# A change to a kernel

A Trainium2 kernel in raw Bass. Each change is traced through the code before it is run; then its result is given, and at the end why.

## The inputs

From the reference program:

~~~python
D_MODEL = 1024
BATCH = 1
SEQ = 1024
DEPTH = 2
SC_GROUPS = 8
SC_GROUP_DIM = 64
SC_WIDTH = SC_GROUPS * SC_GROUP_DIM
CONV_WIDTH = 3
ATT_HEADS = 8
HEAD_DIM = 64
IDX_HEADS = 4
IDX_DIM = 64
TOPK_MAX = 256
Q_BLOCK = 128
ROT_DIM = HEAD_DIM // 4
ROPE_THETA = 500000.0
IDX_SCALE = (IDX_HEADS * IDX_DIM) ** -0.5
ATT_SCALE = HEAD_DIM ** -0.5
SG_GROUPS = 8
SG_GROUP_DIM = 64
SG_WIDTH = SG_GROUPS * SG_GROUP_DIM
SG_CHUNK = 128
GLA_HEADS = 4
GLA_DK = 64
GLA_DV = 128
GLA_RANK = 16
GLA_CHUNK = 64
GATE_NORMALIZER = 16.0
D_FF = 2816
EPS = 1e-6
LN_EPS = 1e-5
N_EVEN = (DEPTH + 1) // 2
N_ODD = DEPTH // 2
EVEN_SIZES = (3 * SC_WIDTH, ATT_HEADS * HEAD_DIM, HEAD_DIM, HEAD_DIM, IDX_HEADS * IDX_DIM, IDX_DIM, IDX_HEADS)
EVEN_COLS = int(sum(EVEN_SIZES))
EVEN_SPLIT = tuple(int(c) for c in np.cumsum(EVEN_SIZES)[:-1])
EVEN_MIX = SC_WIDTH + ATT_HEADS * HEAD_DIM
ODD_COLS = int(sum(ODD_SIZES))
ODD_SPLIT = tuple(int(c) for c in np.cumsum(ODD_SIZES)[:-1])
def setup_inputs(seed: int = 0) -> dict:
    key = jax.random.key(seed)
    ks = iter(jax.random.split(key, 32))
    def nrm(shape, scale):
        return jax.random.normal(next(ks), shape, jnp.float32) * scale
    def gain(shape):
        return 1.0 + nrm(shape, 0.1)
    x = nrm((BATCH, SEQ, D_MODEL), 1.0)
    offsets = jax.random.randint(next(ks), (BATCH, 1), 0, 1024, dtype=jnp.int32)
    positions = jnp.arange(SEQ, dtype=jnp.int32)[None, :] + offsets
    return {
        'x': x,
        'positions': positions,
        'ev_norm': gain((N_EVEN, D_MODEL)),
        'ev_w_in': nrm((N_EVEN, D_MODEL, EVEN_COLS), D_MODEL ** -0.5),
        'sc_conv_w': nrm((N_EVEN, CONV_WIDTH, SC_WIDTH), CONV_WIDTH ** -0.5),
        'q_norm': gain((N_EVEN, HEAD_DIM)),
        'k_norm': gain((N_EVEN, HEAD_DIM)),
        'ev_w_out': nrm((N_EVEN, EVEN_MIX, D_MODEL), EVEN_MIX ** -0.5),
        'od_norm': gain((N_ODD, D_MODEL)),
        'od_w_in': nrm((N_ODD, D_MODEL, ODD_COLS), D_MODEL ** -0.5),
        'sg_ln_g': gain((N_ODD, SG_WIDTH)),
        'sg_ln_b': nrm((N_ODD, SG_WIDTH), 0.1),
        'sg_w': nrm((N_ODD, SG_GROUPS, SG_CHUNK, SG_CHUNK), SG_CHUNK ** -0.5),
        'sg_b': gain((N_ODD, SG_GROUPS, SG_CHUNK)),
        'gla_w_gate': nrm((N_ODD, GLA_RANK, GLA_HEADS * GLA_DK), GLA_RANK ** -0.5),
        'gla_b_gate': nrm((N_ODD, GLA_HEADS * GLA_DK), 0.1),
        'gla_o_norm': gain((N_ODD, GLA_DV)),
        'od_w_out': nrm((N_ODD, ODD_MIX, D_MODEL), ODD_MIX ** -0.5),
        'ffn_norm': gain((DEPTH, D_MODEL)),
        'ffn_w_up': nrm((DEPTH, D_MODEL, 2 * D_FF), D_MODEL ** -0.5),
        'ffn_conv_w': nrm((DEPTH, CONV_WIDTH, 2 * D_FF), CONV_WIDTH ** -0.5),
        'ffn_conv_b': nrm((DEPTH, 2 * D_FF), 0.01),
        'ffn_w_down': nrm((DEPTH, D_FF, D_MODEL), D_FF ** -0.5),
    }
def setup_inputs(seed=0):
    import zlib
    import numpy as np
    out = dict(_drawn_inputs(seed))
    spreads = {}
    factors = {'q_norm': 5.163, 'k_norm': 4.957, 'gla_b_gate': 4.522, 'ffn_conv_b': 6.054}
    for name, (base, spread) in spreads.items():
        noise = np.random.default_rng([zlib.crc32(name.encode()), seed]).standard_normal(out[name].shape)
        drawn = base * np.exp(spread * noise) if base else spread * noise
        out[name] = __import__('jax').numpy.asarray(drawn.astype(out[name].dtype))
    for name, factor in factors.items():
        out[name] = (out[name] * factor).astype(out[name].dtype)
    return out
~~~

## The kernel

This version passes the check below. Parts that the changes do not touch are left out, as marked.

~~~python
from contextlib import ExitStack
import concourse.bass as bass
from concourse import mybir
F32 = mybir.dt.float32
F16 = mybir.dt.float16
I32 = mybir.dt.int32
U8 = mybir.dt.uint8
ALU = mybir.AluOpType
ACT = mybir.ActivationFunctionType
AX_X = mybir.AxisListType.X
P = 128
D = 1024
T = 1024
KT = D // P
NB = T // P
HALF = 512
W_SCALE = 256.0
W_UNSCALE = 1.0 / W_SCALE
# ... lines 19 to 21 left out
HEADS, HD = 8, 64
# ... lines 23 to 35 left out
LEVELS = 6
RECT_STEPS = 4
HEAD_PAIR = (1, 0, 3, 2)
GATE_NORM = 16.0
D_FF = 2816
FT = D_FF // P
# ... lines 42 to 56 left out
VEC_AT = {}
# ... lines 58 to 63 left out
def build(nc, t, out):
    ctx = ExitStack()
    with ctx:
# ... lines 67 to 70 left out
        ps = ctx.enter_context(nc.psum_tensor("ps", [P, 8, HALF], F32))
        def pair(i):
            return ps[:, 2 * i:2 * i + 2, :].rearrange("p a b -> p (a b)")
        xT = sb("xT", [P, KT, T])
        h_hi = sb("h_hi", [P, KT, T], F16)
        h_lo = sb("h_lo", [P, KT, T], F16)
        stage = sb("stage", [P, 2, 1024])
        w_scaled = sb("w_scaled", [P, 1024])
# ... lines 79 to 89 left out
        A_WORDS, A_FRONT = 23584, 2560
        arena_all = sb("arena", [P, A_FRONT + A_WORDS])
        arena = arena_all[:, A_FRONT:]
        def view(at, shape, dt=F32):
            n = 1
            for s in shape:
                n *= s
            words = n if dt == F32 or dt == I32 else n // 2
            assert -A_FRONT <= at and at + words <= A_WORDS, (at, words)
            v = arena_all[:, A_FRONT + at:A_FRONT + at + words]
            if dt != F32:
                v = v.bitcast(dt)
            if len(shape) == 2:
                v = v.rearrange("p (a b) -> p a b", b=shape[1])
            elif len(shape) == 3:
                v = v.rearrange("p (a b c) -> p a b c", b=shape[1], c=shape[2])
            return v
# ... lines 107 to 163 left out
                signs.append(sign_row[:, _at:_at + P * (_b + 1)])
        class Rows:
            def __init__(self, rows):
                self.rows = rows
# ... lines 168 to 175 stand in the diff
        top_hi, top_lo = view(8192, [3, 4, HALF], F16), view(8192 + 3072, [3, 4, HALF], F16)
        set_hi, set_lo = ([{nk: view(14336 + 3584 * s + 1792 * part, [7, nk * P], F16) for nk in (2, 3, 4)} for s in range(2)]
                          for part in range(2))
        def sums_b(nk):
            return view(21504, [2, nk * P])
        p1_kept, u2_kept, u3_kept = view(22528, [HALF]), view(23040, [HALF]), stat[:, 1, 0:HALF]
# ... lines 182 to 225 left out
        w_parts, w_split, unit_done = sem("w_parts"), sem("w_split"), sem("unit_done")
# ... lines 227 to 237 left out
        gate_low, GATE_LOW0 = gain_made, 2
# ... lines 239 to 247 left out
        x_added = sem("x_added")
        X0 = 32
        su_landed, su_scaled, su_sum, su_read, p1_copied, t_made, t_hi, t_low = x_landed
        mask_step, MASK_STEPS = sem("mask_step"), 4 + 2 * LEVELS
        prod_done, cross_step, su_hi, su_split = sem("prod_done"), sem("cross_step"), sem("su_hi"), sem("su_split")
        low_made, LOW0 = tw_hi_made, KT
        kept, t_sum, BEFORE = x_turned, x_evict, 2 * NB
        su_read_up = mask_step
        tap2_done, conv_step, conv_done = sem("tap2_done"), sem("conv_step"), sem("conv_done")
        silu_done, hid_f, hid_hi_done, hid_done = sem("silu_done"), sem("hid_f"), sem("hid_hi_done"), sem("hid_done")
# ... lines 258 to 279 left out
        go_done, go_sq, go_rms, go_step, go_f, go_silu, go_hi, go_mix = (
            sem("go_done"), sem("go_sq"), sem("go_rms"), sem("go_step"), sem("go_f"),
            sem("go_silu"), sem("go_hi"), sem("go_mix"))
# ... lines 283 to 292 stand in the diff
            nu += count
            nr += ring
        WOVEN = [("down", 0), ("down", 1), ("tm", 0), ("down", 2), ("tm", 1), ("down", 3), ("tm", 2), ("down", 4), ("tm", 3),
# ... lines 296 to 299 left out
        GROUPS = [(0, 6), (6, 6), (12, 4), (16, 6)]
        LAST = GROUPS[-1][0]
        PAIRS = KT // 2
        P1, P6, P5, P7, P2, P4, P3 = range(1, 8)
        U2, U3, C22, C21, C12 = range(1, 6)
        A11, A12, A22, S1, S3, S2, S4 = range(7)
        B11, T1, B21, B22, T2, T3, T4 = range(7)
        EV_AT = 0
        DOWN_AT = {(layer, g): 10 + layer * (20 + 8 * (len(GROUPS) - 1)) + 8 * g for layer in range(2) for g in range(len(GROUPS))}
        OD_AT = DOWN_AT[0, len(GROUPS) - 1] + 10
# ... lines 310 to 324 stand in the diff
            return f < LAST
        def late(f):
            return 0 < f < LAST and f == GROUPS[group_of(f)][0]
        def tiles_of(p):
# ... lines 329 to 340 stand in the diff
            return BEFORE + 3 * (layer * LAST // 2 + f // 2) + {B11: 1, T1: 2, B21: 3}[op]
        def low_at(layer, f, op):
            return LOW0 + 2 * (layer * LAST // 2 + f // 2) + {B21: 1, T2: 2}[op]
        def highs_of(f):
            if not blocked(f):
                return ["all"]
            if late(f):
                return [B11]
            return [B21, T2, T3, T4] if f % 2 else [B11, T1]
        hid_high_at = {}
        for _layer in range(2):
# ... lines 352 to 384 stand in the diff
            return p - 1
        def diag_at(p, b, hh):
            at = 2 * (NB * p + b) + hh
# ... lines 388 to 398 left out
        def col_unit(w, c0):
            return w.rearrange("(k p) c -> p k c", p=P)[:, :, bass.ds(c0, P)]
        def k_of(ap, n):
            return ap.rearrange("p (k m) -> p k m", m=P)[:, 0:n, :]
# ... lines 403 to 440 left out
        def _(sp):
# ... lines 442 to 470 left out
            sp.wait_ge(w_split, KT)
            def stream(name, units_in_body, bodies, src):
                with sp.Fori(0, bodies) as i:
                    for u in range(units_in_body):
                        n = unit0[name] + u + i * units_in_body
                        ap, nk = src(i, u)
                        sp.wait_ge(w_split, n - 1)
                        sp.sem_inc(sp_passed, 1)
                        load(ap, u % 2, k_of(stage[:, u % 2, :], nk))
            def ffn_stream(layer):
                up, down = t["ffn_w_up"][layer], t["ffn_w_down"][layer]
# ... lines 482 to 507 stand in the diff
                down_u0 = unit0[f"down{layer}c"]
                if layer == 0:
                    for n, (kind, i) in enumerate(WOVEN, unit0["down0c_and_tm"]):
                        row = stage[:, n % 2, :]
                        sp.wait_ge(w_split, n - 1)
# ... lines 513 to 544 left out
        def _(pool):
# ... lines 546 to 620 left out
            def norm_lows(n, m0=0, m1=2 * KT):
                for m in range(m0, m1):
                    hf, k = divmod(m, KT)
                    if low_by_pool(n, k):
                        pool.wait_ge(hhi_ready, 16 * n + m + 1)
                        cols = slice(hf * HALF, (hf + 1) * HALF)
                        nc.gpsimd.tensor_tensor(h_lo[:, k, cols], h_f32(n, m), h_hi[:, k, cols],
                                                ALU.subtract).then_inc(h_ready_pool, 1)
            def su_first(layer, p):
                j, nk = cross_of(layer, p), tiles_of(p)
                gate, up = (halves(p, raw_of(p, u)) for u in range(2))
                sums_a = w_scaled[:, 0:2 * nk * P].rearrange("p (s i c) -> p s i c", s=2, c=P)
                hi, lo = (by_tile(a[su_of(layer, p) % 2][nk]) for a in (set_hi, set_lo))
                pool.wait_ge(su_scaled, X0 + su_of(layer, p) + 1)
                if p == 0:
# ... lines 636 to 642 stand in the diff
                G.tensor_tensor(lo[:, A22, :], up[:, 1, :], hi[:, A22, :], ALU.subtract).then_inc(su_read_up, 1)
            def su_second(layer, p):
                j, nk = cross_of(layer, p), tiles_of(p)
                gate = halves(p, raw_of(p, 0))
                sums_a = w_scaled[:, 0:2 * nk * P].rearrange("p (s i c) -> p s i c", s=2, c=P)
                sums = by_tile(sums_b(nk))
                hi, lo = (by_tile(a[su_of(layer, p) % 2][nk]) for a in (set_hi, set_lo))
                pool.wait_ge(su_sum, X0 + 4 * j + 1)
                G.tensor_tensor(sums[:, 0, :], sums_a[:, 0, :], gate[:, 0, :], ALU.subtract).then_inc(su_sum, 1)
                pool.wait_ge(su_sum, X0 + 4 * j + 3)
                G.tensor_tensor(sums[:, 1, :], gate[:, 1, :], sums[:, 0, :], ALU.subtract).then_inc(su_sum, 1)
                G.tensor_tensor(lo[:, A11:A12 + 1, :], gate, hi[:, A11:A12 + 1, :], ALU.subtract).then_inc(su_read, 1)
            def su_low_sums(layer, p):
                nk = tiles_of(p)
                sums_a = w_scaled[:, 0:2 * nk * P].rearrange("p (s c) -> p s c", s=2)
                hi, lo = (a[su_of(layer, p) % 2][nk] for a in (set_hi, set_lo))
                pool.wait_ge(su_hi, hi_count(layer, p))
                pool.wait_ge(su_sum, X0 + 4 * cross_of(layer, p) + 4)
# ... lines 661 to 672 stand in the diff
                hi, lo = (top_hi[:, op], top_lo[:, op]) if op < 3 else (b_of(h_hi, 0, 1), b_of(h_lo, 0, 1))
                G.tensor_tensor(lo, src, hi, ALU.subtract).then_inc(t_low, 1)
            def split_woven(down_words):
                for n, (kind, i) in enumerate(WOVEN, unit0["down0c_and_tm"]):
                    s, u = n % 2, i % 2
                    if (kind, i) == ("tm", 0):
                        pool.wait_ge(prod_done, 7 * cross_of(1, 0))
                        pool.wait_ge(cross_step, 5 * cross_of(1, 0))
# ... lines 681 to 691 left out
                    else:
                        words = down_words if kind == "down" else KT * P
                        late = kind == "down" and i >= 6
                        hi, lo = (tail_hi[u], tail_lo[u]) if late else (w_hi[:, u, 0:words], w_lo[:, u, 0:words])
                        ring = None if late else ring0["down0c"] + (i if kind == "down" else 6 + i)
                        split(n, s, stage[:, s, 0:words], w_scaled[:, 0:words], hi, lo, ring)
            def ffn_split(layer):
                split_up(layer)
                norm_lows(1 + 2 * layer, 0, KT)
# ... lines 701 to 711 stand in the diff
                su_low_sums(layer, 1)
# ... lines 713 to 719 stand in the diff
                if layer == 0:
                    split_woven(nf * P)
                    return
                for m in range(KT):
                    split_ring(unit0["down1c"] + m, m, nf * P, ring0["down1c"] + m)
            for i, k in enumerate(TW_BY_POOL):
# ... lines 726 to 728 left out
                nc.gpsimd.tensor_scalar(w_scaled[:, 0:EV_TM], tw_raw[k], W_SCALE, 1.0, ALU.mult, ALU.mult).then_inc(w_parts, 2)
# ... lines 730 to 783 left out
        def _(pe):
# ... lines 785 to 852 left out
            def tail_units(base, nk, weights, hi, lo, k0, pairs, split_at, between):
                for hf in range(2):
                    for mi in range(2):
# ... lines 856 to 858 left out
                        for k in range(nk):
                            wh, wl = (w[mi][:, k * P:(k + 1) * P] for w in weights)
# ... lines 861 to 867 left out
            def turns_out(t0, t1):
                for t in range(t0, t1):
                    b, g = TURNS_OUT[t]
                    if t in (0, 12):
                        pe.wait_ge(x_added, 2 + X_ALL - (2 if t == 0 else 0))
                    if 4 <= t < 12:
                        pe.wait_ge((out_act, out_dve)[t % 2], (t - 4) // 2 + 1)
                    for j in range(4):
                        k = 4 * g + j
# ... lines 877 to 899 stand in the diff
                    name, p0, early = f"down{layer}c", 2 * bank_set(f0 + nf - 2), 10 - nf
                    def part(m, k0, k1):
                        for k in range(k0, k1):
                            if m == 0 and k in (0, nf - 2, nf - 1):
                                pe.wait_ge(hid_done, 2 + FT * layer + f0 + {0: nf - 2, nf - 2: nf - 1, nf - 1: nf}[k])
                            wh, wl = (k_of(w[:, m, :], 8)[:, k, :] for w in (w_hi, w_lo))
# ... lines 906 to 922 left out
                    with pe.Fori(0, 2) as i:
                        for mi in range(2):
                            pe.wait_ge(x_added, i * 2 + (at + 3 + mi))
                            pe.wait_ge(w_split, i * (2 * step) + (ready + (2 + mi) * step))
                            three_pass(mi, nf, hid_hi, hid_lo, 0, pair(p0 + mi), True, True).then_inc(unit_done, 1)
# ... lines 928 to 930 left out
                                   {(1, 0, 3): lambda: norm_sums(2, 0), (1, 1, 1): lambda: spread(2, 0)})
                    else:
                        tail_units(at, nf, [[w[:, mi, :] for mi in range(2)] for w in (w_hi, w_lo)], hid_hi, hid_lo, 0,
# ... lines 934 to 958 stand in the diff
                        for k in range(nk):
                            wh, wl = (a[s][nk][:, w, k * P:(k + 1) * P] for a in (set_hi, set_lo))
                            for pss, (left, b) in enumerate(((wh, b_hi), (wh, b_lo), (wl, b_hi))):
                                last = mm(ps[:, bank, :], left, b[:, k, :], start=(fresh and k == 0 and pss == 0),
                                          stop=(k == nk - 1 and pss == 2), skip_group_check=True)
                        last.then_inc(prod_done, 1)
                    f = tile_of(p - 2)
                    if f is not None:
                        pe.wait_ge(hid_f, FT * layer + f + 1)
# ... lines 968 to 1346 left out
        def _(act):
# ... lines 1348 to 1356 left out
                A(work[:, 2 + b % 2, :], x_tok[:, b, :], ACT.Square, accum_out=rms8[:, b:b + 1]).then_inc(sq_ready, 1)
            def su_scale(layer, p):
                q = su_of(layer, p)
# ... lines 1360 to 1385 stand in the diff
                A(hi[:, A22, :], up[:, 1, :], ACT.Copy).then_inc(su_hi, 1)
            def su_hi_sums(layer, p):
                j, nk = cross_of(layer, p), tiles_of(p)
                hi = set_hi[su_of(layer, p) % 2][nk]
                act.wait_ge(su_sum, X0 + 4 * j + 2)
                A(hi[:, S1:S3 + 1, :], w_scaled[:, 0:2 * nk * P].rearrange("p (s c) -> p s c", s=2), ACT.Copy)
                act.wait_ge(su_sum, X0 + 4 * j + 4)
                A(hi[:, S2:S4 + 1, :], sums_b(nk), ACT.Copy).then_inc(su_hi, 1)
# ... lines 1394 to 1547 left out
                        evict(b - 1, None)
            evict(NB - 1, None)
            def residual_squares(base, n):
# ... lines 1551 to 1580 stand in the diff
                    act.wait_ge(conv_done, 2 * (c0 + f) + 6)
                    A(pair(2 * bank_set(f)), work[:, 2 * bank_set(f), :], ACT.Silu).then_inc(silu_done, 1)
                def high(f, op, src, two=False):
                    dst = hid_two(f, 0, op) if two else hid_block(f, 0, op)
                    A(dst, src, ACT.Copy).then_inc(hid_hi_done, 1)
                def keep(row, half, src):
                    A(work[:, row, half * HALF:(half + 1) * HALF], src, ACT.Copy).then_inc(kept, 1)
                def highs(f):
                    x, z, y, v = (4 * bank_set(f) + b for b in range(4))
                    act.wait_ge(hid_f, c0 + f + 1)
                    if not blocked(f):
                        A(hid_hi.rows[f - LAST], pair(2 * bank_set(f) + 1), ACT.Copy).then_inc(hid_hi_done, 1)
                    elif f % 2 == 0:
                        keep(0, 0, ps[:, y, :])
                        if not late(f):
                            high(f, B11, ps[:, y, :])
                        act.wait_ge(t_sum, t_at(layer, f, T1))
                        if not late(f):
# ... lines 1599 to 1606 stand in the diff
                        for op, bank in ((T2, z), (T3, v), (T4, z)):
                            act.wait_ge(t_sum, t_at(layer, f, op))
                            high(f, op, ps[:, bank, :])
                def late_high(f):
                    act.wait_ge(prod_done, 7 * (cross_of(layer, ITEMS.index(("up", f + 1)) - 1) + 1))
                    act.wait_ge(kept, kept_at(layer, f, T1))
                    high(f, B11, work[:, 0, :].rearrange("p (a c) -> p a c", a=2), two=True)
                def keep_p1(p):
                    j = cross_of(layer, p)
# ... lines 1616 to 1635 stand in the diff
                    if p and before is not None:
                        tap2(before, 0)
                    if p + 1 < NI:
                        su_hi_raw(layer, p + 1)
# ... lines 1640 to 1800 left out
        def _(dve):
# ... lines 1802 to 2212 left out
            def ffn(layer):
                norm(1 + 2 * layer, VEC_AT["ffn_norm"] + 8 * layer, ("ev_out", "od_out")[layer], ((0, 1), HEAD_PAIR)[layer])
                c0 = FT * layer
                n11, n21, n12, n22 = (plain_h[:, at:at + 4, :] for at in (0, 4, 8, 12))
# ... lines 2217 to 2230 stand in the diff
                    if j or step > U2:
                        dve.wait_ge(cross_step, 5 * j + step - 1)
                    out_, a, b = {U2: (u2_kept, p1_kept, y), U3: (u3_kept, u2_kept, w), C22: (w, u3_kept, z),
# ... lines 2234 to 2241 stand in the diff
                            t0, tap = 2 - j, f + (2 * j + g) * FT
                            V.scalar_tensor_tensor(out=acc[:, t0:], in0=y[:, 0:T - t0], scalar=fvec[:, layer, tap:tap + 1],
                                                   in1=acc[:, t0:], op0=ALU.mult,
                                                   op1=ALU.add).then_inc(conv_step if j else conv_done, 1)
                            if j:
                                dve.wait_ge(conv_step, n + 1)
                def hidden(f):
                    s = bank_set(f)
                    dve.wait_ge(silu_done, c0 + f + 1)
                    dve.wait_ge(conv_done, 2 * (c0 + f) + 6)
# ... lines 2252 to 2262 left out
                def sums(f, op):
                    x, z, y, v = (ps[:, 4 * bank_set(f) + b, :] for b in range(4))
                    first, t1 = (work[:, 0, half * HALF:(half + 1) * HALF] for half in range(2))
                    out_, a, b, needs = {T1: (v, v, first, (kept, kept_at(layer, f, B11))), T2: (z, v, t1, (kept, kept_at(layer, f, T1))),
# ... lines 2267 to 2271 left out
                def chain_begin(f):
                    hidden(f)
                    if not blocked(f):
                        return
                    sums(f, T2 if f % 2 else T1)
                def chain_end(f):
                    at = 4 * bank_set(f)
                    x, z, y, v = (ps[:, at + b, :] for b in range(4))
                    if not blocked(f):
                        dve.wait_ge(hid_hi_done, hid_high_at[layer, f, "all"])
                        V.tensor_tensor(hid_lo.rows[f - LAST], pair(2 * bank_set(f) + 1), hid_hi.rows[f - LAST],
                                        ALU.subtract).then_inc(hid_done, 1)
                    elif f % 2:
                        low(f, B21, ps[:, at + 2:at + 4, :], two=True)
                        dve.wait_ge(hid_hi_done, hid_high_at[layer, f, T2])
                        dve.wait_ge(low_made, low_at(layer, f, B21))
                        sums(f, T3)
                        low(f, T2, z)
                        dve.wait_ge(t_sum, t_at(layer, f, T3))
                        dve.wait_ge(low_made, low_at(layer, f, T2))
                        sums(f, T4)
                        low(f, T3, v)
                        low(f, T4, z, last=True)
                    elif not late(f):
                        low(f, B11, y)
                        dve.wait_ge(kept, kept_at(layer, f, T1))
                        low(f, T1, v, last=True)
                def late_low(f):
                    low(f, B11, work[:, 0, :].rearrange("p (a c) -> p a c", a=2), last=True, two=True)
                def add_tiles(p, u):
                    _, g, i = ITEMS[p]
# ... lines 2303 to 2329 stand in the diff
                    cross(p, C12)
                    if f is None:
                        add_tiles(p, 0)
# ... lines 2333 to 2542 left out
~~~

## The check

Each version is built for the chip and then run in the instruction-level simulator with its race detector on. The run must end, and the outputs must be finite and agree with the reference within bounds. A version can fail by a data race, a semaphore race, a deadlock, NaN or inf, wrong values, a read of memory that it has not written, or a refusal by the build. The simulator fills memory that was never written with NaN and refuses most reads of bytes that still belong to an earlier tile.

## Change 1, to the kernel above

~~~diff
--- before.py
+++ after.py
@@ -168,8 +168,7 @@
             def __getitem__(self, at):
                 _, k, cols = at
                 return self.rows[k][:, cols]
-        def block_at(c, nk, n=1):
-            return view(-A_FRONT + c * nk * (HALF // 2), [n, nk, HALF], F16)
+        gated = view(-A_FRONT, [3, 14, HALF], F16)
         hid_hi = Rows([view(4608 + 512 * k, [T], F16) for k in range(6)])
         hid_lo = Rows([view(7680 if k == 0 else 1536 + 512 * k, [T], F16) for k in range(6)])
         plain_h = view(0, [2 * KT, HALF])
@@ -283,10 +282,10 @@
         sections = []
         unit0, ring0 = {}, {}
         nu = nr = 0
-        order = [("ev_tm", 8, 0), ("ev_sc", 12, 12), ("ev_out_a", 8, 8), ("ev_out", 8, 10), ("up0", 2, 2), ("plain0", 0, 2),
+        order = [("ev_tm", 8, 0), ("ev_sc", 12, 12), ("ev_out_a", 8, 8), ("ev_out", 8, 10), ("up0", 2, 2), ("plain0", 0, 4),
                  ("down0c", 0, 10), ("od_r_a", 0, 2),
                  ("down0c_and_tm", 18, 0), ("od_r_b", 2, 2),
-                 ("od_u", 4, 4), ("od_kq", 4, 4), ("od_out_a", 6, 6), ("od_out", 2, 2), ("od_out_b", 6, 8), ("up1", 2, 2), ("plain1", 0, 2),
+                 ("od_u", 4, 4), ("od_kq", 4, 4), ("od_out_a", 6, 6), ("od_out", 2, 2), ("od_out_b", 6, 8), ("up1", 2, 2), ("plain1", 0, 4),
                  ("down1c", 8, 10)]
         for name, count, ring in order:
             unit0[name], ring0[name] = nu, nr
@@ -310,15 +309,16 @@
         X_ALL = DOWN_AT[1, len(GROUPS) - 1] + 10
         ITEMS = []
         for _g, (_f0, _nf) in enumerate(GROUPS):
-            ITEMS += [("up", f) for f in range(2 if _g == 0 else _f0 + 1, _f0 + _nf)]
+            ITEMS += [("up", f) for f in range(3 if _g == 0 else _f0 + 1, _f0 + _nf)]
             if _f0 != LAST:
                 ITEMS += [("up", _f0 + _nf)] + [("down", _g, i) for i in range(PAIRS)]
         NI = len(ITEMS)
+        FIRST, SECOND = -2, -1
         LAST_DOWN = ITEMS.index(("down", len(GROUPS) - 2, PAIRS - 1))
         def is_up(p):
-            return ITEMS[p][0] == "up"
+            return p < 0 or ITEMS[p][0] == "up"
         def tile_of(p):
-            return p + 2 if p < 0 else (ITEMS[p][1] if is_up(p) else None)
+            return p + 3 if p < 0 else (ITEMS[p][1] if is_up(p) else None)
         def group_of(f):
             return max(g for g, (f0, _) in enumerate(GROUPS) if f >= f0)
         def blocked(f):
@@ -329,12 +329,14 @@
             return 4 if is_up(p) else GROUPS[ITEMS[p][1]][1] // 2
         def bank_set(f):
             return f % 2
+        def bank_of(p):
+            return (p + 1) % 2
         def su_of(layer, p):
-            return layer * (NI + 1) + p + 1
+            return layer * (NI + 2) + p + 2
         def cross_of(layer, p):
             return layer * NI + p
         def hi_count(layer, p):
-            return layer * (2 * NI + 1) + 2 * (p + 1) + 1
+            return layer * (2 * NI + 3) + 2 * (p + 2) + 1
         def t_at(layer, f, op):
             return BEFORE + 4 * (layer * LAST // 2 + f // 2) + {T1: 1, T2: 2, T3: 3, T4: 4}[op]
         def kept_at(layer, f, op):
@@ -352,33 +354,35 @@
             for _f in range(FT):
                 for _what in highs_of(_f):
                     hid_high_at[_layer, _f, _what] = len(hid_high_at) + 1
-        def hid_blocks(part, op, nk, n=1):
-            c = {B11: part * 2, T1: part * 2 + 1, B21: 4 + 2 * part, B22: 5 + 2 * part, T2: 8 + part, T3: 10 + part, T4: 12 + part}[op]
-            return block_at(c, nk, n)
+        def block_of(part, op):
+            return {B11: part * 2, T1: part * 2 + 1, B21: 4 + 2 * part, B22: 5 + 2 * part, T2: 8 + part, T3: 10 + part, T4: 12 + part}[op]
+        def hid_blocks(part, op, nk):
+            return gated[:, 0:nk, block_of(part, op), :]
         def hid_block(f, part, op):
-            f0, nf = GROUPS[group_of(f)]
-            return hid_blocks(part, op, nf // 2)[:, 0, (f - f0) // 2, :]
+            return gated[:, (f - GROUPS[group_of(f)][0]) // 2, block_of(part, op), :]
         def hid_two(f, part, op):
-            f0, nf = GROUPS[group_of(f)]
-            return hid_blocks(part, op, nf // 2, 2)[:, :, (f - f0) // 2, :]
+            c = block_of(part, op)
+            return gated[:, (f - GROUPS[group_of(f)][0]) // 2, c:c + 2, :]
         def raw_of(p, u):
-            if p < 0:
+            if p == FIRST:
                 return arena[:, 8192 + 1024 * u:][:, 0:1024]
             n = tiles_of(p) * 2 * P
             at = n * (ITEMS[p][2] % 2) if n <= HALF else 0
             return stage[:, u, at:at + n]
         def raw_pair(p):
-            if p < 0:
+            if p == FIRST:
                 return arena[:, 8192:10240]
             n = tiles_of(p) * 2 * P
             at = n * (ITEMS[p][2] % 2) if n <= HALF else 0
             return stage[:, :, at:at + n]
         def halves(p, raw):
-            if p < 0 or is_up(p):
+            if is_up(p):
                 return raw.rearrange("p (h i c) -> p h i c", h=2, c=P)
             return raw.rearrange("p (i h c) -> p h i c", h=2, c=P)
         def by_tile(ap):
             return ap.rearrange("p s (i c) -> p s i c", c=P)
+        def up_read(layer, p):
+            return MASK_STEPS + layer * (NI + 1) + p + 2
         def raw_before(p):
             if tiles_of(p) * 2 * P <= HALF:
                 return p - (1 if ITEMS[p][2] == 0 else 2)
@@ -482,26 +486,25 @@
                 dv = down.rearrange("(k p) c -> p k c", p=P)
                 def load_raw(p, u):
                     raw = raw_of(p, u)
-                    if p < 0 or is_up(p):
-                        sp.dma_start(k_of(raw, 8), col_unit(up, (tile_of(p) if p >= 0 else 1) * P + u * D_FF)).then_inc(su_landed, 16)
+                    if is_up(p):
+                        sp.dma_start(k_of(raw, 8), col_unit(up, tile_of(p) * P + u * D_FF)).then_inc(su_landed, 16)
                     else:
                         _, g, i = ITEMS[p]
                         f0, nf = GROUPS[g]
                         sp.dma_start(k_of(raw, nf), dv[:, f0:f0 + nf, (2 * i + u) * P:(2 * i + u + 1) * P]).then_inc(su_landed, 16)
                 sp.wait_ge(unit_done, ring0[("ev_out", "od_out")[layer]] + 1)
-                load_raw(-1, 0)
-                load_raw(-1, 1)
+                load_raw(FIRST, 0)
+                load_raw(FIRST, 1)
                 stream(f"up{layer}", 2, 1, lambda i, u: (col_unit(up, i * P + u * D_FF), 8))
+                sp.wait_ge(w_split, unit0[f"up{layer}"] + 2)
+                load_raw(SECOND, 0)
+                load_raw(SECOND, 1)
                 for p in range(NI):
-                    if p == 0:
-                        sp.wait_ge(w_split, unit0[f"up{layer}"] + 2)
-                    else:
-                        sp.wait_ge(su_read_up, MASK_STEPS + cross_of(layer, raw_before(p)) + 1)
-                        if raw_before(p) < p - 1:
-                            sp.wait_ge(su_landed, X0 + 32 * su_of(layer, p))
+                    sp.wait_ge(su_read_up, up_read(layer, raw_before(p)))
+                    if raw_before(p) < p - 1:
+                        sp.wait_ge(su_landed, X0 + 32 * su_of(layer, p))
                     load_raw(p, 1)
-                    if p:
-                        sp.wait_ge(su_read, X0 + su_of(layer, raw_before(p)) + 1)
+                    sp.wait_ge(su_read, X0 + su_of(layer, raw_before(p)) + 1)
                     load_raw(p, 0)
                 sp.wait_ge(su_read, X0 + su_of(layer, NI - 1) + 1)
                 f0, nf = GROUPS[-1]
@@ -636,7 +639,7 @@
                     pool.wait_ge(w_split, unit0[f"up{layer}"] + 2)
                 if j:
                     pool.wait_ge(su_split, j)
-                    pool.wait_ge(su_hi, hi_count(layer, p - 1) if p else hi_count(0, NI - 1))
+                pool.wait_ge(su_hi, hi_count(layer, p - 1))
                 G.tensor_tensor(sums_a[:, 0, :], up[:, 0, :], up[:, 1, :], ALU.add).then_inc(su_sum, 1)
                 G.tensor_tensor(sums_a[:, 1, :], gate[:, 0, :], up[:, 0, :], ALU.subtract).then_inc(su_sum, 1)
                 pool.wait_ge(su_hi, hi_count(layer, p) - 1)
@@ -661,12 +664,16 @@
                 G.tensor_tensor(lo[:, S1:S3 + 1, :], sums_a, hi[:, S1:S3 + 1, :], ALU.subtract)
                 G.tensor_tensor(lo[:, S2:S4 + 1, :], sums_b(nk), hi[:, S2:S4 + 1, :], ALU.subtract).then_inc(su_split, 1)
             def first_low(layer, u):
-                hi, lo = (a[su_of(layer, -1) % 2][4][:, 2 * u:2 * u + 2, :].rearrange("p b c -> p (b c)") for a in (set_hi, set_lo))
+                hi, lo = (a[su_of(layer, FIRST) % 2][4][:, 2 * u:2 * u + 2, :].rearrange("p b c -> p (b c)") for a in (set_hi, set_lo))
                 if u == 0:
                     pool.wait_ge(gate_high, GATE_HIGH0 + layer + 1)
                 else:
-                    pool.wait_ge(su_hi, hi_count(layer, -1))
-                G.tensor_tensor(lo, raw_of(-1, u), hi, ALU.subtract).then_inc((gate_low, su_read)[u], 1)
+                    pool.wait_ge(su_hi, hi_count(layer, FIRST))
+                G.tensor_tensor(lo, raw_of(FIRST, u), hi, ALU.subtract).then_inc((gate_low, su_read)[u], 1)
+            def second_low(layer, u):
+                hi, lo = (a[su_of(layer, SECOND) % 2][4][:, 2 * u:2 * u + 2, :].rearrange("p b c -> p (b c)") for a in (set_hi, set_lo))
+                pool.wait_ge(su_hi, hi_count(layer, SECOND) - 1 + u)
+                G.tensor_tensor(lo, raw_of(SECOND, u), hi, ALU.subtract).then_inc((su_read, su_read_up)[u], 1)
             def top_low(layer, i, n_hi, op):
                 pool.wait_ge(t_hi, X0 + 4 * layer + n_hi)
                 src = plain_h[:, (8, 0, 12, 4)[op]:(8, 0, 12, 4)[op] + 4, :]
@@ -701,11 +708,13 @@
                 first_low(layer, 0)
                 norm_lows(1 + 2 * layer, KT, 2 * KT)
                 first_low(layer, 1)
+                second_low(layer, 0)
+                second_low(layer, 1)
                 su_first(layer, 0)
                 su_second(layer, 0)
-                su_low_sums(layer, 0)
                 top_low(layer, 1, 1, 1)
                 top_low(layer, 2, 3, 2)
+                su_low_sums(layer, 0)
                 su_first(layer, 1)
                 top_low(layer, 3, 4, 3)
                 su_second(layer, 1)
@@ -713,7 +722,8 @@
                 for p in range(2, NI):
                     su_first(layer, p)
                     su_second(layer, p)
-                    su_low_sums(layer, p)
+                    if p != LAST_DOWN + 1:
+                        su_low_sums(layer, p)
                 nf = GROUPS[-1][1]
                 pool.wait_ge(su_split, cross_of(layer, NI - 1) + 1)
                 pool.wait_ge(prod_done, 7 * (cross_of(layer, LAST_DOWN) + 1))
@@ -877,23 +887,40 @@
                         last = tr(ps[:, 4 + t % 4 if t < 12 else t - 12, j * P:(j + 1) * P], xT[:, k, b * P:(b + 1) * P], ident[:])
                     last.then_inc(out_turned, 1)
             def ffn(layer):
-                c0, s0 = 2 * FT * layer + 4, su_of(layer, -1)
+                c0 = 2 * FT * layer + 4
                 pe.wait_ge(conv_done, c0)
                 pe.wait_ge(w_split, unit0[f"up{layer}"] + 2)
                 first_two_units(1 + 2 * layer)
-                hi, lo = set_hi[s0 % 2][4], set_lo[s0 % 2][4]
-                for g in range(2):
-                    if g == 0:
-                        pe.wait_ge(gate_low, GATE_LOW0 + layer + 1)
-                    else:
-                        pe.wait_ge(su_read, X0 + s0 + 1)
-                    for k in range(KT):
-                        wh, wl = (w[:, 2 * g + k // 4, k % 4 * P:(k % 4 + 1) * P] for w in (hi, lo))
-                        for pss, (w, a) in enumerate(((wh, h_hi), (wh, h_lo), (wl, h_hi))):
-                            for hf in range(2):
-                                last = mm(pair(2 + g)[:, hf * HALF:(hf + 1) * HALF], w, a[:, k, hf * HALF:(hf + 1) * HALF],
-                                          start=(k == 0 and pss == 0), stop=(k == KT - 1 and pss == 2))
-                    last.then_inc(unit_done, 1)
+                def set_free(p):
+                    f = tile_of(p)
+                    if f is None:
+                        pe.wait_ge(x_added, 2 + DOWN_AT[layer, ITEMS[p][1]] + 2 * ITEMS[p][2] + 2)
+                        return
+                    if not late(f):
+                        pe.wait_ge(hid_done, 2 + FT * layer + f + 1)
+                    if blocked(f) and f % 2 == 0:
+                        pe.wait_ge(kept, kept_at(layer, f, T1))
+                def plain(p):
+                    q, s = su_of(layer, p), bank_set(tile_of(p))
+                    hi, lo = set_hi[q % 2][4], set_lo[q % 2][4]
+                    for g in range(2):
+                        if p == FIRST:
+                            pe.wait_ge(*((su_read, X0 + q + 1) if g else (gate_low, GATE_LOW0 + layer + 1)))
+                        elif g == 0:
+                            pe.wait_ge(hid_f, FT * layer + tile_of(p - 2) + 1)
+                            pe.wait_ge(su_read, X0 + q + 1)
+                        else:
+                            set_free(p - 2)
+                            pe.wait_ge(su_read_up, up_read(layer, p))
+                        for k in range(KT):
+                            wh, wl = (w[:, 2 * g + k // 4, k % 4 * P:(k % 4 + 1) * P] for w in (hi, lo))
+                            for pss, (w, a) in enumerate(((wh, h_hi), (wh, h_lo), (wl, h_hi))):
+                                for hf in range(2):
+                                    last = mm(pair(2 * s + g)[:, hf * HALF:(hf + 1) * HALF], w, a[:, k, hf * HALF:(hf + 1) * HALF],
+                                              start=(k == 0 and pss == 0), stop=(k == KT - 1 and pss == 2))
+                        last.then_inc(unit_done, 1)
+                plain(FIRST)
+                plain(SECOND)
                 def down():
                     f0, nf = GROUPS[-1]
                     at = DOWN_AT[layer, len(GROUPS) - 1]
@@ -934,25 +961,16 @@
                                    (p0, p0 + 1), [ready + 6 + mi for mi in range(2)],
                                    {(1, 0, 2): lambda: turns_out(0, 4), (1, 1, 1): lambda: turns_out(4, 8)})
                         turns_out(8, 16)
-                def set_free(p):
-                    f = tile_of(p)
-                    if f is None:
-                        pe.wait_ge(x_added, 2 + DOWN_AT[layer, ITEMS[p][1]] + 2 * ITEMS[p][2] + 2)
-                        return
-                    if not late(f):
-                        pe.wait_ge(hid_done, 2 + FT * layer + f + 1)
-                    if blocked(f) and f % 2 == 0:
-                        pe.wait_ge(kept, kept_at(layer, f, T1))
                 def item(p):
                     j, s, nk = cross_of(layer, p), su_of(layer, p) % 2, tiles_of(p)
-                    x, z, y, v = (4 * (p % 2) + b for b in range(4))
+                    x, z, y, v = (4 * bank_of(p) + b for b in range(4))
                     if is_up(p):
                         tops = [(top_hi[:, op], top_lo[:, op]) for op in range(3)]
                         right = {A11: (b_of(h_hi, 0, 0), b_of(h_lo, 0, 0)), S2: tops[1], S1: tops[0], S3: tops[2],
                                  A12: (b_of(h_hi, 1, 0), b_of(h_lo, 1, 0)), A22: (b_of(h_hi, 0, 1), b_of(h_lo, 0, 1)),
                                  S4: (b_of(h_hi, 1, 1), b_of(h_lo, 1, 1))}
                     else:
-                        right = {w: [hid_blocks(part, op, nk)[:, 0] for part in range(2)] for w, op in
+                        right = {w: [hid_blocks(part, op, nk) for part in range(2)] for w, op in
                                  ((A11, B11), (S2, T2), (S1, T1), (S3, T3), (A12, B21), (A22, T4), (S4, B22))}
                     def product(bank, w, fresh):
                         b_hi, b_lo = right[w]
@@ -1360,26 +1378,29 @@
                 act.wait_ge(su_landed, X0 + 32 * (q + 1))
                 A(raw_pair(p), raw_pair(p), ACT.Copy, scale=W_SCALE).then_inc(su_scaled, 1)
             def scale_second(layer, u):
-                q = su_of(layer, 0)
+                q = su_of(layer, SECOND)
                 act.wait_ge(su_landed, X0 + 32 * (q + 1))
-                last = A(raw_of(0, u), raw_of(0, u), ACT.Copy, scale=W_SCALE)
+                last = A(raw_of(SECOND, u), raw_of(SECOND, u), ACT.Copy, scale=W_SCALE)
                 if u:
                     last.then_inc(su_scaled, 1)
             def first_raw_high(layer, u):
-                q = su_of(layer, -1)
+                q = su_of(layer, FIRST)
                 act.wait_ge(su_scaled, X0 + q + 1)
                 act.wait_ge(unit_done, ring0[f"up{layer}"])
-                A(set_hi[q % 2][4][:, 2 * u:2 * u + 2, :].rearrange("p b c -> p (b c)"), raw_of(-1, u),
+                A(set_hi[q % 2][4][:, 2 * u:2 * u + 2, :].rearrange("p b c -> p (b c)"), raw_of(FIRST, u),
                   ACT.Copy).then_inc((gate_high, su_hi)[u], 1)
+            def second_raw_high(layer, u):
+                q = su_of(layer, SECOND)
+                act.wait_ge(su_scaled, X0 + q + 1)
+                A(set_hi[q % 2][4][:, 2 * u:2 * u + 2, :].rearrange("p b c -> p (b c)"), raw_of(SECOND, u),
+                  ACT.Copy).then_inc(su_hi, 1)
             def su_hi_raw(layer, p):
                 q, nk = su_of(layer, p), tiles_of(p)
                 hi = by_tile(set_hi[q % 2][nk])
                 gate, up = (halves(p, raw_of(p, u)) for u in range(2))
                 act.wait_ge(su_scaled, X0 + q + 1)
-                if p == 0:
-                    act.wait_ge(unit_done, ring0[f"up{layer}"])
-                elif p == 1:
-                    act.wait_ge(unit_done, ring0[f"plain{layer}"] + 2)
+                if p < 2:
+                    act.wait_ge(unit_done, ring0[f"plain{layer}"] + 2 * p + 2)
                 else:
                     act.wait_ge(prod_done, 7 * (cross_of(layer, p - 2) + 1))
                 A(hi[:, A11:A12 + 1, :], gate, ACT.Copy)
@@ -1551,30 +1572,32 @@
                 with act.Fori(0, 3) as i:
                     for mi in range(2):
                         square(n, base, i * 2 + mi, mi)
-                su_scale(n // 2, -1)
+                su_scale(n // 2, FIRST)
             residual_squares(EV_AT, 1)
             def ffn(layer):
                 norm(1 + 2 * layer, (EV_AT, OD_AT)[layer])
                 c0 = FT * layer
                 def top_high(n, op):
                     act.wait_ge(t_made, X0 + 5 * layer + n)
-                    act.wait_ge(su_read, X0 + su_of(layer, -1) + 1)
+                    act.wait_ge(su_read, X0 + su_of(layer, FIRST) + 1)
                     at = (8, 0, 12, 4)[op]
                     hi = top_hi[:, op] if op < 3 else b_of(h_hi, 0, 1)
                     A(hi, plain_h[:, at:at + 4, :], ACT.Copy).then_inc(t_hi, 1)
                 def tap2(f, g):
                     s = bank_set(f)
+                    if f < 3:
+                        act.wait_ge(unit_done, ring0[f"up{layer}"] + 2 * f + g + 1)
                     if f < 2:
-                        act.wait_ge(unit_done, ring0[(f"up{layer}", f"plain{layer}")[f]] + g + 1)
                         act.wait_ge(hid_done, 2 + c0)
                     else:
-                        j = cross_of(layer, ITEMS.index(("up", f)))
-                        act.wait_ge(cross_step, 5 * j + (C12, C21)[g])
-                        act.wait_ge(prod_done, 7 * j + (P2, P4)[g])
                         if g:
                             act.wait_ge(hid_f, c0 + f - 1)
                         elif blocked(f - 2):
                             act.wait_ge(t_sum, t_at(layer, f - 2, T4 if s else T3))
+                    if f >= 3:
+                        j = cross_of(layer, ITEMS.index(("up", f)))
+                        act.wait_ge(cross_step, 5 * j + (C12, C21)[g])
+                        act.wait_ge(prod_done, 7 * j + (P2, P4)[g])
                     A(work[:, 2 * s + g, :], pair(2 * s + g), ACT.Identity, bias=fvec[:, layer, f + (6 + g) * FT:f + (6 + g) * FT + 1],
                       scale=fvec[:, layer, f + (4 + g) * FT:f + (4 + g) * FT + 1]).then_inc(tap2_done, 1)
                 def silu(f):
@@ -1599,8 +1622,8 @@
                             high(f, T1, ps[:, v, :])
                         keep(0, 1, ps[:, v, :])
                     else:
-                        if f == 1:
-                            act.wait_ge(t_low, X0 + 3 * layer + 3)
+                        if f in (1, 3):
+                            act.wait_ge(t_low, X0 + 3 * layer + f)
                         keep(2, 0, ps[:, y, :])
                         act.wait_ge(t_sum, t_at(layer, f, T2))
                         high(f, B21, ps[:, y:v + 1, :], two=True)
@@ -1616,20 +1639,27 @@
                     act.wait_ge(prod_done, 7 * j + P1)
                     if j:
                         act.wait_ge(cross_step, 5 * j - 5 + U2)
-                    A(p1_kept, ps[:, 4 * (p % 2), :], ACT.Copy).then_inc(p1_copied, 1)
-                su_hi_raw(layer, 0)
+                    A(p1_kept, ps[:, 4 * bank_of(p), :], ACT.Copy).then_inc(p1_copied, 1)
                 tap2(0, 0)
                 tap2(0, 1)
-                su_hi_sums(layer, 0)
+                second_raw_high(layer, 0)
+                second_raw_high(layer, 1)
+                silu(0)
+                highs(0)
                 top_high(3, 1)
                 top_high(3, 0)
                 top_high(3, 2)
-                silu(0)
-                highs(0)
-                su_scale(layer, 1)
+                su_scale(layer, 0)
                 tap2(1, 0)
                 tap2(1, 1)
-                act.wait_ge(unit_done, ring0[f"plain{layer}"] + 2)
+                su_hi_raw(layer, 0)
+                su_hi_sums(layer, 0)
+                silu(1)
+                highs(1)
+                su_scale(layer, 1)
+                tap2(2, 0)
+                tap2(2, 1)
+                act.wait_ge(unit_done, ring0[f"plain{layer}"] + 4)
                 top_high(4, 3)
                 for p in range(NI):
                     f, before = tile_of(p), tile_of(p - 1)
@@ -2217,14 +2247,15 @@
                 by_dve, by_pool = h_parts(1 + 2 * layer, 1)
                 dve.wait_ge(h_ready, by_dve)
                 dve.wait_ge(h_ready_pool, by_pool)
-                for n, (out_, a, b, op) in enumerate(((n22, n22, n12, ALU.subtract), (n12, n12, n11, ALU.subtract),
-                                                      (n11, n22, n11, ALU.add), (n21, n21, n11, ALU.subtract))):
+                def top_sum(n):
+                    out_, a, b, op = ((n22, n22, n12, ALU.subtract), (n12, n12, n11, ALU.subtract),
+                                      (n11, n22, n11, ALU.add), (n21, n21, n11, ALU.subtract))[n]
                     if n:
                         dve.wait_ge(t_made, X0 + 5 * layer + n)
                     V.tensor_tensor(out_, a, b, op).then_inc(t_made, 1)
                 def cross(p, step):
                     j = cross_of(layer, p)
-                    x, z, y, w = (ps[:, 4 * (p % 2) + b, :] for b in range(4))
+                    x, z, y, w = (ps[:, 4 * bank_of(p) + b, :] for b in range(4))
                     dve.wait_ge(prod_done, 7 * j + {U2: P6, U3: P7, C22: P7, C21: P4, C12: P3}[step])
                     if step == U2:
                         dve.wait_ge(p1_copied, X0 + j + 1)
@@ -2234,8 +2265,8 @@
                                   C21: (y, u3_kept, y), C12: (z, u2_kept, z)}[step]
                     V.tensor_tensor(out_, a, b, ALU.add).then_inc(cross_step, 1)
                 def conv(f):
-                    for g in ((0, 1) if f < 2 else (1, 0)):
-                        s, n = bank_set(f), 2 * (c0 + f) + (g if f < 2 else 1 - g)
+                    for g in ((0, 1) if f < 3 else (1, 0)):
+                        s, n = bank_set(f), 2 * (c0 + f) + (g if f < 3 else 1 - g)
                         dve.wait_ge(tap2_done, n + 1)
                         acc, y = work[:, 2 * s + g, :], pair(2 * s + g)
                         for j in (1, 0):
@@ -2303,27 +2334,42 @@
                     j, m = cross_of(layer, p), 2 * i + u
                     dve.wait_ge(cross_step, 5 * j + (C12, C21)[u])
                     dve.wait_ge(prod_done, 7 * j + (P2, P4)[u])
-                    V.scalar_tensor_tensor(out=xT[:, m, :], in0=pair(2 * (p % 2) + u), scalar=W_UNSCALE, in1=xT[:, m, :],
+                    V.scalar_tensor_tensor(out=xT[:, m, :], in0=pair(2 * bank_of(p) + u), scalar=W_UNSCALE, in1=xT[:, m, :],
                                            op0=ALU.mult, op1=ALU.add).then_inc(x_added, 1)
+                def split_sums(p):
+                    nk = tiles_of(p)
+                    sums_a = w_scaled[:, 0:2 * nk * P].rearrange("p (s c) -> p s c", s=2)
+                    hi, lo = (a[su_of(layer, p) % 2][nk] for a in (set_hi, set_lo))
+                    dve.wait_ge(su_hi, hi_count(layer, p))
+                    dve.wait_ge(su_sum, X0 + 4 * cross_of(layer, p) + 4)
+                    V.tensor_tensor(lo[:, S1:S3 + 1, :], sums_a, hi[:, S1:S3 + 1, :], ALU.subtract)
+                    V.tensor_tensor(lo[:, S2:S4 + 1, :], sums_b(nk), hi[:, S2:S4 + 1, :], ALU.subtract).then_inc(su_split, 1)
+                top_sum(0)
                 conv(0)
+                top_sum(1)
+                chain_begin(0)
+                top_sum(2)
+                top_sum(3)
+                chain_end(0)
                 dve.wait_ge(t_hi, X0 + 4 * layer + 2)
                 V.tensor_tensor(top_lo[:, 0], n12, top_hi[:, 0], ALU.subtract).then_inc(t_made, 1)
-                chain_begin(0)
                 conv(1)
-                chain_end(0)
+                chain_begin(1)
+                chain_end(1)
+                conv(2)
                 for p in range(NI):
                     f, before = tile_of(p), tile_of(p - 1)
                     if f is not None and late(f - 1):
                         late_low(f - 1)
                     cross(p, U2)
-                    if p and before is not None:
+                    if before is not None:
                         chain_begin(before)
                     cross(p, U3)
                     cross(p, C22)
-                    if p == 0:
-                        chain_begin(before)
                     if before is not None:
                         chain_end(before)
+                    if p == LAST_DOWN:
+                        split_sums(p + 1)
                     cross(p, C21)
                     if f is None:
                         add_tiles(p, 1)
~~~

### Trace

1. Hunks in order.
- `gated`, fp16 [3,14,512] from word -2560, replaces the packed `block_at`.
- Rings `plain0`/`plain1` go from 2 to 4.
- ITEMS starts at tile 3. FIRST=-2 and SECOND=-1 are tiles 1 and 2. `bank_of`, `su_of`, `hi_count` and `up_read` are renumbered.
- `hid_block`, `hid_two` and `hid_blocks` index `gated`; `raw_of(SECOND)` is `stage`.
- SP loads SECOND after the two up units and gates every later item on `up_read`/`su_read`.
- Pool gets `second_low`, a changed order of `top_low` against `su_low_sums`, and skips the low sums of `LAST_DOWN + 1`.
- PE gets `plain(p)` for two tiles and an earlier `set_free`.
- ACT gets `second_raw_high`, new `tap2` waits, a t_low wait for tiles 1 and 3, and a new prologue.
- DVE interleaves `top_sum`, does tiles 0 and 1 and conv(2) before the loop, and gets `split_sums`.

2. Item numbering. Group 0 gives up3, 4, 5 at p=0..2, up6 at 3, downs 4..7. Then up7 is 8, up12 is 13, downs 14..17, up13 is 18, up16 is 21, downs 22..25, up17..21 are 26..30. NI=31 and LAST_DOWN=25. Does the bank match the tile? `bank_of(0)=1` and bank_set(3)=1; p=3 gives 0 for tile 6; p=8 gives 1 for tile 7; p=26 gives 1 for tile 17; p=30 gives 1 for tile 21. All agree, and the tail keeps pairs 0 and 1 through bank_set(20)=0.

3. Counters. su_hi gets one from FIRST, two from `second_raw_high`, two per item: 3+62=65 per layer. `hi_count` gives 1, 3, 5 for p=-2, -1, 0 and steps by 65. su_read gets one each from FIRST, SECOND and the items, 33, equal to the `su_of` step. su_read_up gets SECOND plus 31 = 32, and `up_read` steps by NI+1=32 with SECOND at MASK_STEPS+1. su_landed rises 32 for each of 33 loads. unit_done is 2 for up and 4 for plain, which the ring declares. The layer step of `su_of` is 33, as 32+1 was, so layer 1 begins with the same weight set as before.

4. Space. `gated` needs 3*14*256=10752 words, -2560 to 8192, inside the view assertion and touching `top_hi` at 8192 without overlap. `gated[:, 0:nk, c, :]` is [P,nk,512], and `b[:,k,:]` takes one 512-column block. `hid_two` takes adjacent blocks c and c+1: B11/T1 are 0,1 and 2,3; B21/B22 are 4,5 and 6,7. The shapes agree with the two-block sources.

5. Does `gated` destroy plain_h too early? n11 is 0..2048, n21 2048..4096, n12 4096..6144, n22 6144..8192. Tile 0 writes -2560..-1536, clear of all. Tile 1 writes -1536..1024, so T3 and T4 enter n11. Its highs wait `t_low, X0 + 3*layer + 1`, which `top_low(layer, 1, 1, 1)` meets after reading plain_h[0:4]; `top_high(3, 1)` is earlier on ACT, and top_sum(3) is earlier on DVE than the hid_f(1) that ACT awaits. Tile 2 writes 1024..2048, still n11. Tile 3 writes 2048..4608 and waits t_low 3, after `top_low(layer, 3, 4, 3)` read n21 and top_low 2 read n22. The n12 words are also read by the DVE `top_lo[:, 0]` instruction, which precedes hid_f(3) in DVE order. Tiles 4 and 5 come later still. Those lifetimes are separated.

6. Group ends. Group 2 has nk=2, so its blocks end at 4608. Tile 16's rows are 4608..5120 and 7680..8192, both outside. Tile 17's low row at 2048 falls in k=1, c=4,5; chain_end(17) runs at p=27, after `cross(p, C22)` waited for products of item 27, hence PE has finished downs 22..25. Late tiles 6 and 12 write B11 and T1 only in `late_high` and, behind it, `late_low`, after prod_done through the downs. The changed stride brings no early overwrite.

7. SECOND's data path. SP loads stage after w_split reaches up+2. `scale_second` waits for X0+64 and increments su_scaled to X0+2, for which `second_raw_high` waits. Its call site is left out, but the function remains the one already called for the stage unit. Pool's `second_low(0)` waits su_hi 2 and the u=1 call waits 3, so ACT's reads of each stage half are over before su_read or su_read_up releases SP. Load (0,1) waits for the up half and load (0,0) for the gate half. PE g=0 waits su_read X0+2, g=1 waits up_read(-1).

8. Reuse of weight sets. Item 0 takes FIRST's set; `su_hi_raw(0)` waits plain+2. Item 1 takes SECOND's and waits plain+4. Pool writes the lows after ACT's su_hi of the same item, so it inherits both waits.

9. PSUM for tile 2. g=0 fills banks 0,1 after hid_f reaches 1. tile_of(-3)=0, so hidden(0) has consumed pair(0), and T1 of tile 0 lives in bank 3. g=1 fills banks 2,3 after hid_done for tile 0 and `kept_at(..., T1)`, which cover DVE's lows and ACT's reads. Item 0 uses `tile_of(-2)`=1 for its own release. No pairing of engines on a bank is left unordered.

10. Can the prologue cycle? ACT: tap2(0), second highs, silu(0), highs(0), three top_highs. DVE: top_sum(0), conv(0), top_sum(1), chain_begin(0), top_sum(2), top_sum(3), chain_end(0). `top_high(3, ...)` needs t_made 3, and DVE reaches it with tap2(0), silu(0) and keep of tile 0, which ACT issued earlier. DVE's conv(2) then meets tap2(2,*). top_high(4,3) waits for plain+4, so PE's plain reads of h_hi are over before that block is replaced. No cycle is visible.

11. First loop trip. ACT skips tap2(before,0) at p=0, since it is done; the matching tap2(.,1) line is left out. DVE now begins chain 2 between U2 and U3, needing silu(2) and keep(2), which is the order it uses for p=1 onward. top_low(3) follows su_first(1), whose su_hi comes from ACT's su_hi_raw(1) in trip 0; highs(3) waits only in trip 1.

12. `split_sums(26)` at DVE trip 25. It waits su_hi of item 26 and su_sum 4*j+4. Those need su_first/su_second(26) on Pool and ACT's trip 25, none of which needs C21 of item 25 in the printed lines. Both operands are SBUF from partition 0 and legal on VectorE. Is su_split met by different increments? Pool's su_first(26) waited su_split 26 before DVE can start, and su_first(27) waits 27, DVE's increment, before Pool adds more or rewrites w_scaled and sums_b. The two writers are serialised.

13. Does step 12 leave the low set unprotected? su_hi_raw(26) waits prod_done 7*25, so item 24's reads of that set ended first. The DVE writes inherit that through su_hi.

14. Weighing. Numbering, lifetimes and waits agree in all printed places. The riskiest new access is tile 1 and tile 3 writing `gated` over live plain_h, closed by `act.wait_ge(t_low, X0 + 3 * layer + f)`. The remaining doubt is ACT's omitted loop lines and the call sites of scale_second. The forecast is a pass.

Verdict before the run: it passes the check (chance of passing: 82 in 100).

### Result

The version failed with a data race.

~~~text
RaceCondition: Single-core race (core 0)
READ(arena) without proper synchronization with prior op WRITE(arena) which is Pool instruction #388, but this READ is only synchronized with Pool instructions through #387.
Prior Instruction I-1548 :  PL TensorTensor out=[dt.float16@arena_set+37376:[[52288, 128], [1, 1024]]] in=[dt.float32@stage_set:[[2048, 128], [1, 1024]], dt.float16@arena_set+33792:[[52288, 128], [1, 1024]]] op=AluOpType.subtract  update:S[x_landed3]++1
Current Instruction I-8335 :  PE Matmult out=[dt.float32@ps_set+2048:[[4096, 128], [1, 512]]] in=[dt.float16@h_hi_set:[[8192, 128], [1, 512]], dt.float16@arena_set+37376:[[52288, 128], [1, 128]]] start_tensor_calc=False stop_tensor_calc=False tile_size=(128, 128) tile_position=(0, 0) 
~~~

## Trying a fix

The message says that a PE matmul reads fp16 at `arena_set+37376` ordered only after Pool #387, while Pool #388 writes there and increments `x_landed3`, which is `su_read`. Word 2560+14336+1792=18688 is fp16 element 37376, so this is A11 of `set_lo` 0. Output 2048 is bank 4. Both fit item 26 of layer 0: `su_of` is 28 and `bank_of` is 1. `su_second` increments `su_sum` a fourth time (#387), and only then writes `lo[:, A11:A12 + 1, :]` (#388). While Pool made the low sums, `su_split` followed #388 in its order. Of Pool's work the new `split_sums(p + 1)` waits only for `su_sum` 4*j+4, so DVE's `su_split` can arrive before #388. PE likely waits on `su_split` in left-out lines. `split_sums` must also wait for this item's `su_read`, which makes `su_split` cover the whole low set again for every waiter. It is the only printed DVE increment of `su_split`, and both layers use it.

~~~diff
--- before.py
+++ after.py
@@ -2343,4 +2343,5 @@
                     dve.wait_ge(su_hi, hi_count(layer, p))
                     dve.wait_ge(su_sum, X0 + 4 * cross_of(layer, p) + 4)
+                    dve.wait_ge(su_read, X0 + su_of(layer, p) + 1)
                     V.tensor_tensor(lo[:, S1:S3 + 1, :], sums_a, hi[:, S1:S3 + 1, :], ALU.subtract)
                     V.tensor_tensor(lo[:, S2:S4 + 1, :], sums_b(nk), hi[:, S2:S4 + 1, :], ALU.subtract).then_inc(su_split, 1)
~~~

FIRST, SECOND and each item add one to `su_read`, so item 26 brings it to X0+29 in layer 0 and X0+62 in layer 1, equal to `su_of`+1. Pool issues that subtraction straight after the fourth `su_sum` with no further wait, so no cycle appears. Item 27's increment follows `su_first(27)`, which waits for DVE's `su_split`, so the count is not raced. What remains is a fault later in layer 0 or in layer 1 that this race hid; a pass is likely. Chance of passing: 84 in 100.

The patched version passed the check.

The pass confirms that the added wait removes the race and lets nothing else fail the check; the patched version was not run on a chip. It cures the fault, and only keeps DVE's two subtractions for item `LAST_DOWN + 1` from overlapping Pool's last write in `su_second`. The change otherwise stands whole, and no other printed place needs the wait. That PE waits on `su_split` was a guess at left-out lines, marked as likely.

## Why change 1 failed

The rule that decides the case is that unsynchronised engines touching one memory are a real hazard; the Trainium skill states it (Trainium Architecture — The Big Picture). Before the change, Pool's own order protected these lines: `su_low_sums` raised `su_split` after `su_second` had written the low blocks. The wait that cures the race stands on DVE alone, so PE's read is ordered behind something that DVE does after it. In the printed lines the increment that announces this low set is DVE's `su_split`, though PE's own wait is left out. A chip could use stale low weights; how often is not run.

The trace in hindsight. Step 12 went wrong. It checked for a cycle, for legal operands, for mixed increments of `su_split` and for the safety of `w_scaled` and `sums_b` from the next item; those checks hold. It never asked what a wait on `su_split` used to imply. In `su_second` the fourth `su_sum` increment stands one line above the `lo[:, A11:A12 + 1, :]` write, so the printed order showed that DVE's wait stops one instruction short.

Step 13 looked only at earlier readers of the set, never at the item's own low write and its coming reader. Step 14 then said that waits agree in all printed places, which is false for `split_sums`, and named the `gated` overlap as the riskiest access; `split_sums` was riskier. The item numbers, NI=31, LAST_DOWN=25 and the counter steps recount correctly, and with the one wait added the patched version passed.

To carry over. When a semaphore's increment moves to another engine, list every earlier write on the old engine that its waiters relied on, and check that the new engine, or the waiter itself, waits for the last of them, not for an increment one instruction earlier.
